# Widening the seven-product block scheme in both output projections from four to five of the eight contraction quads

A Trainium2 kernel in raw Bass, reviewed for correctness before it was run.

## The reference

~~~python
import jax, jax.numpy as jnp
from jax import lax
import numpy as np
D_MODEL = 2048
BATCH = 1
SEQ = 256
DEPTH = 2
HEAD_DIM = 128
N_SB_HEADS = D_MODEL // (2 * HEAD_DIM)
N_FOX_HEADS = D_MODEL // (2 * HEAD_DIM)
SB_WIDTH = N_SB_HEADS * HEAD_DIM
FOX_WIDTH = N_FOX_HEADS * HEAD_DIM
IN_WIDTH = 3 * SB_WIDTH + 3 * FOX_WIDTH + N_FOX_HEADS
N_MLA_HEADS = 16
Q_LORA_RANK = 512
KV_LORA_RANK = 512
QK_NOPE_DIM = 128
QK_ROPE_DIM = 64
QK_HEAD_DIM = QK_NOPE_DIM + QK_ROPE_DIM
V_HEAD_DIM = 128
DOWN_WIDTH = Q_LORA_RANK + KV_LORA_RANK + QK_ROPE_DIM
D_FF = 4 * D_MODEL
BLOCK_Q = 128
ROPE_THETA = 10000.0
EPS = 1e-6
FORGET_BIAS_CENTER = 3.0
N_EVEN = (DEPTH + 1) // 2
N_ODD = DEPTH // 2
kernel_name = "hybrid_stickbreak_fox_mla_sqrelu"
def rmsnorm(x, g):
    x32 = x.astype(jnp.float32)
    y = x32 * lax.rsqrt(jnp.mean(x32 * x32, axis=-1, keepdims=True) + EPS)
    return (y * g.astype(jnp.float32)).astype(x.dtype)
def to_heads(t, n_heads):
    b, s, _ = t.shape
    return t.reshape(b, s, n_heads, -1).transpose(0, 2, 1, 3)
def query_blocks(q):
    b, h, s, d = q.shape
    return q.reshape(b, h, s // BLOCK_Q, BLOCK_Q, d).transpose(2, 0, 1, 3, 4)
def merge_blocks(o):
    nb, b, h, bq, d = o.shape
    return o.transpose(1, 0, 3, 2, 4).reshape(b, nb * bq, h * d)
def stick_breaking_attention(q, k, v):
    s = q.shape[2]
    scale = q.shape[-1] ** -0.5
    key_pos = jnp.arange(s)
    def one_block(args):
        qb, q0 = args
        z = jnp.einsum('bhqd,bhkd->bhqk', qb, k,
                       preferred_element_type=jnp.float32) * scale
        q_pos = q0 + jnp.arange(BLOCK_Q)
        strict = key_pos[None, :] < q_pos[:, None]
        log_beta = jax.nn.log_sigmoid(z)
        log_one_minus = jnp.where(strict, jax.nn.log_sigmoid(-z), 0.0)
        suffix = lax.cumsum(log_one_minus, axis=3, reverse=True) - log_one_minus
        w = jnp.where(strict, jnp.exp(log_beta + suffix), 0.0)
        return jnp.einsum('bhqk,bhkd->bhqd', w.astype(v.dtype), v,
                          preferred_element_type=jnp.float32).astype(v.dtype)
    starts = jnp.arange(s // BLOCK_Q, dtype=jnp.int32) * BLOCK_Q
    return merge_blocks(lax.map(one_block, (query_blocks(q), starts)))
def causal_softmax_attention(q, k, v, log_decay_cum=None):
    s = q.shape[2]
    scale = q.shape[-1] ** -0.5
    key_pos = jnp.arange(s)
    def one_block(args):
        qb, q0 = args
        logits = jnp.einsum('bhqd,bhkd->bhqk', qb, k,
                            preferred_element_type=jnp.float32) * scale
        if log_decay_cum is not None:
            f_q = lax.dynamic_slice_in_dim(log_decay_cum, q0, BLOCK_Q, axis=2)
            logits = logits + f_q[..., :, None] - log_decay_cum[..., None, :]
        q_pos = q0 + jnp.arange(BLOCK_Q)
        causal = key_pos[None, :] <= q_pos[:, None]
        p = jax.nn.softmax(jnp.where(causal, logits, -jnp.inf), axis=-1)
        return jnp.einsum('bhqk,bhkd->bhqd', p.astype(v.dtype), v,
                          preferred_element_type=jnp.float32).astype(v.dtype)
    starts = jnp.arange(s // BLOCK_Q, dtype=jnp.int32) * BLOCK_Q
    return merge_blocks(lax.map(one_block, (query_blocks(q), starts)))
def apply_rope(t, positions):
    half = t.shape[-1] // 2
    inv_freq = ROPE_THETA ** (-jnp.arange(half, dtype=jnp.float32) / half)
    ang = positions.astype(jnp.float32)[:, None, :, None] * inv_freq
    cos, sin = jnp.cos(ang), jnp.sin(ang)
    t32 = t.astype(jnp.float32)
    t1, t2 = t32[..., :half], t32[..., half:]
    return jnp.concatenate([t1 * cos - t2 * sin, t2 * cos + t1 * sin], axis=-1).astype(t.dtype)
def sb_fox_mixer(h, w_in, b_f, fox_q_g, fox_k_g, w_o):
    proj = h @ w_in
    cuts = np.cumsum([SB_WIDTH] * 3 + [FOX_WIDTH] * 3)
    q_sb, k_sb, v_sb, q_fx, k_fx, v_fx, f_logit = jnp.split(proj, cuts, axis=-1)
    o_sb = stick_breaking_attention(to_heads(q_sb, N_SB_HEADS),
                                    to_heads(k_sb, N_SB_HEADS),
                                    to_heads(v_sb, N_SB_HEADS))
    log_f = jax.nn.log_sigmoid(f_logit.astype(jnp.float32) + b_f.astype(jnp.float32))
    log_f_cum = jnp.cumsum(log_f, axis=1).transpose(0, 2, 1)
    q_f = rmsnorm(to_heads(q_fx, N_FOX_HEADS), fox_q_g)
    k_f = rmsnorm(to_heads(k_fx, N_FOX_HEADS), fox_k_g)
    o_fx = causal_softmax_attention(q_f, k_f, to_heads(v_fx, N_FOX_HEADS), log_f_cum)
    return jnp.concatenate([o_sb, o_fx], axis=-1) @ w_o
def mla_mixer(h, positions, w_down, q_a_g, kv_a_g, w_uq, w_ukv, q_g, k_g, w_o):
    b, s, _ = h.shape
    down = h @ w_down
    c_q, c_kv, k_pe = jnp.split(down, [Q_LORA_RANK, Q_LORA_RANK + KV_LORA_RANK], axis=-1)
    c_q = rmsnorm(c_q, q_a_g)
    c_kv = rmsnorm(c_kv, kv_a_g)
    q = to_heads(c_q @ w_uq, N_MLA_HEADS)
    kv = to_heads(c_kv @ w_ukv, N_MLA_HEADS)
    k_nope, v = kv[..., :QK_NOPE_DIM], kv[..., QK_NOPE_DIM:]
    k_pe = jnp.broadcast_to(k_pe[:, None], (b, N_MLA_HEADS, s, QK_ROPE_DIM))
    k = jnp.concatenate([k_nope, k_pe], axis=-1)
    q = rmsnorm(q, q_g)
    k = rmsnorm(k, k_g)
    q = jnp.concatenate([q[..., :QK_NOPE_DIM], apply_rope(q[..., QK_NOPE_DIM:], positions)], axis=-1)
    k = jnp.concatenate([k[..., :QK_NOPE_DIM], apply_rope(k[..., QK_NOPE_DIM:], positions)], axis=-1)
    o = causal_softmax_attention(q, k, v)
    return o @ w_o
def squared_relu_mlp(h, w_up, w_down):
    a = jnp.square(jax.nn.relu(h @ w_up))
    return a @ w_down
def setup_inputs(seed: int = 0) -> dict:
    key = jax.random.key(seed)
    ks = jax.random.split(key, 24)
    def dense(k, shape, fan_in):
        return jax.random.normal(k, shape, jnp.float32) * (fan_in ** -0.5)
    def gain(k, shape):
        return 1.0 + 0.02 * jax.random.normal(k, shape, jnp.float32)
    x = jax.random.normal(ks[0], (BATCH, SEQ, D_MODEL), jnp.float32)
    offsets = jax.random.randint(ks[1], (BATCH, 1), 0, 2048, dtype=jnp.int32)
    positions = offsets + jnp.arange(SEQ, dtype=jnp.int32)[None, :]
    return {
        "x": x,
        "positions": positions,
        "ln_mix_g": gain(ks[2], (DEPTH, D_MODEL)),
        "ln_mlp_g": gain(ks[3], (DEPTH, D_MODEL)),
        "sf_w_in": dense(ks[4], (N_EVEN, D_MODEL, IN_WIDTH), D_MODEL),
        "sf_b_f": FORGET_BIAS_CENTER + 0.1 * jax.random.normal(ks[5], (N_EVEN, N_FOX_HEADS), jnp.float32),
        "fox_q_g": gain(ks[6], (N_EVEN, HEAD_DIM)),
        "fox_k_g": gain(ks[7], (N_EVEN, HEAD_DIM)),
        "sf_w_o": dense(ks[8], (N_EVEN, SB_WIDTH + FOX_WIDTH, D_MODEL), SB_WIDTH + FOX_WIDTH),
        "mla_w_down": dense(ks[9], (N_ODD, D_MODEL, DOWN_WIDTH), D_MODEL),
        "mla_q_a_g": gain(ks[10], (N_ODD, Q_LORA_RANK)),
        "mla_kv_a_g": gain(ks[11], (N_ODD, KV_LORA_RANK)),
        "mla_w_uq": dense(ks[12], (N_ODD, Q_LORA_RANK, N_MLA_HEADS * QK_HEAD_DIM), Q_LORA_RANK),
        "mla_w_ukv": dense(ks[13], (N_ODD, KV_LORA_RANK, N_MLA_HEADS * (QK_NOPE_DIM + V_HEAD_DIM)), KV_LORA_RANK),
        "mla_q_g": gain(ks[14], (N_ODD, QK_HEAD_DIM)),
        "mla_k_g": gain(ks[15], (N_ODD, QK_HEAD_DIM)),
        "mla_w_o": dense(ks[16], (N_ODD, N_MLA_HEADS * V_HEAD_DIM, D_MODEL), N_MLA_HEADS * V_HEAD_DIM),
        "mlp_w_up": dense(ks[17], (DEPTH, D_MODEL, D_FF), D_MODEL),
        "mlp_w_down": dense(ks[18], (DEPTH, D_FF, D_MODEL), D_FF),
    }
def reference(x, positions, ln_mix_g, ln_mlp_g, sf_w_in, sf_b_f, fox_q_g, fox_k_g, sf_w_o,
              mla_w_down, mla_q_a_g, mla_kv_a_g, mla_w_uq, mla_w_ukv, mla_q_g, mla_k_g,
              mla_w_o, mlp_w_up, mlp_w_down):
    for layer in range(DEPTH):
        i = layer // 2
        h = rmsnorm(x, ln_mix_g[layer])
        if layer % 2 == 0:
            x = x + sb_fox_mixer(h, sf_w_in[i], sf_b_f[i], fox_q_g[i], fox_k_g[i], sf_w_o[i])
        else:
            x = x + mla_mixer(h, positions, mla_w_down[i], mla_q_a_g[i], mla_kv_a_g[i],
                              mla_w_uq[i], mla_w_ukv[i], mla_q_g[i], mla_k_g[i], mla_w_o[i])
        h = rmsnorm(x, ln_mlp_g[layer])
        x = x + squared_relu_mlp(h, mlp_w_up[layer], mlp_w_down[layer])
    return x
_drawn_inputs = setup_inputs
def setup_inputs(seed=0):
    import zlib
    import numpy as np
    out = dict(_drawn_inputs(seed))
    spreads = {}
    factors = {'ln_mix_g': 3.981,
     'sf_b_f': 40.848,
     'fox_q_g': 8.0,
     'fox_k_g': 8.0,
     'mla_q_a_g': 8.0,
     'mla_kv_a_g': 8.0,
     'mla_q_g': 8.0,
     'mla_k_g': 8.0}
    for name, (base, spread) in spreads.items():
        noise = np.random.default_rng([zlib.crc32(name.encode()), seed]).standard_normal(out[name].shape)
        drawn = base * np.exp(spread * noise) if base else spread * noise
        out[name] = __import__('jax').numpy.asarray(drawn.astype(out[name].dtype))
    for name, factor in factors.items():
        out[name] = (out[name] * factor).astype(out[name].dtype)
    return out
~~~

## The kernel before

This version passed the check below.

Parts that the change does not touch are left out, as marked.

~~~python
from contextlib import ExitStack
import math
import numpy as np
import concourse.bass as bass
from concourse import mybir
F32 = mybir.dt.float32
F32R = mybir.dt.float32r
I32 = mybir.dt.int32
ALU = mybir.AluOpType
ACT = mybir.ActivationFunctionType
AX_X = mybir.AxisListType.X
P = 128
T = 256
TT = T // P
D = 2048
KT = D // P
HD = 128
NHG = 8
D_FF = 8192
NB = D_FF // D
RANK = 512
NOPE, ROPE = 128, 64
HALF = ROPE // 2
QKD = NOPE + ROPE
EPS = 1e-6
THETA = 10000.0
NEG = -1e30
SB_SCALE = HD ** -0.5
MLA_SCALE = QKD ** -0.5
N = 512
AHEAD = 4
SLOTS = 4
GROUPS = 4
CKV = (RANK + ROPE) // 2
def full(matrix, col, width=N, k_tiles=KT):
    return [(matrix, 4, 4 * P * l, col, width) for l in range(k_tiles // 4)]
def output_chunks(matrix):
    pairs = [load for both in zip(full(matrix, N), full(matrix, 2 * N)) for load in both]
    return [("o0", "cols", full(matrix, 0)), ("set", "set", pairs), ("o3", "cols", full(matrix, 3 * N))]
def plan_chunks():
    first = []
    for g in range(GROUPS):
        for j, what in enumerate("qkv"):
            col = (3 * (g // 2) + j) * NHG * HD + (g % 2) * N
            if what == "v" and g == 1:
                first.append(("v1a", "rows", full("w_in", col, N // 2)))
                first.append(("v1b", "rows", full("w_in_f", col + N // 2, N // 2 + NHG)))
            else:
                first.append((f"{what}{g}", "rows", full("w_in", col)))
    first += output_chunks("w_o")
    second = [("ckva", "rows", full("w_down", RANK, CKV)),
              ("ckvb", "rows", full("w_down", RANK + CKV, CKV)),
              ("cq", "rows", full("w_down", 0))]
    for g in range(8):
        second.append((f"ukv{g}", "rows", full("w_ukv", g * N, N, 4)))
        second.append((f"uq{g}", "rows", full("w_uq", g * 2 * QKD, 2 * QKD, 4)))
    return first, second + output_chunks("mla_w_o")
MIX0, MIX1 = plan_chunks()
FAST_QUADS = 0, 1, 3, 4, 6, 7
PLAIN_QUADS = 2, 5
OUT_FAST = 1, 3, 5, 7
OUT_PLAIN = 0, 2, 4, 6
OUT_SET = 4 * len(OUT_FAST) + 2 * len(OUT_PLAIN)
OUT_U = (2, 0, 3, 1), (1, 2, 3, 0)
U_BUFFER = 0, 1, 2, 3, 0, 1
BLOCK_PIECES = 32 + 8 + 4 * len(FAST_QUADS) + 2 * len(PLAIN_QUADS) + 8
def pieces_in(chunk):
    return OUT_SET if chunk[1] == "set" else 2 * len(chunk[2])
P_MIX0 = 0
P_MLP0 = sum(pieces_in(c) for c in MIX0)
P_MIX1 = P_MLP0 + NB * BLOCK_PIECES
P_MLP1 = P_MIX1 + sum(pieces_in(c) for c in MIX1)
P_END = P_MLP1 + NB * BLOCK_PIECES
L_MLP0 = sum(len(c[2]) for c in MIX0)
L_MIX1 = L_MLP0 + 32 * NB
L_MLP1 = L_MIX1 + sum(len(c[2]) for c in MIX1)
def block_base(layer, b0):
    return (P_MLP0, P_MLP1)[layer] + BLOCK_PIECES * b0
def block_load(layer, b0):
    return (L_MLP0, L_MLP1)[layer] + 32 * b0
def block_no(layer, b0):
    return (NB + 1) * layer + 1 + b0
def mixer_no(mixer):
    return (NB + 1) * mixer
def fast_before(no):
    return sum(len(OUT_FAST if i % (NB + 1) == 0 else FAST_QUADS) for i in range(no))
def out_quad(q):
    return sum(4 if p in OUT_FAST else 2 for p in range(q))
def pair_loads(layer, b0, l):
    first = block_load(layer, b0) + 20 + 2 * l
    return (first, first + 1) if first % SLOTS != SLOTS - 1 else (first + 1, first)
def block_plan(layer, b0):
    load = block_load(layer, b0)
    plan = [("raw", load + j // 2, j % 2) for j in range(40)]
    for q in range(8):
        one, two = pair_loads(layer, b0, q // 2)
        if q in FAST_QUADS:
            m = FAST_QUADS.index(q)
            plan += [("raw", one, q % 2), ("t13", m, 0), ("t24", m, 0), ("b22", two, q % 2)]
        else:
            plan += [("raw", one, q % 2), ("raw", two, q % 2)]
    return plan + [("raw", load + j // 2, j % 2) for j in range(56, 64)]
def summed_count(no, m):
    return 32 * (fast_before(no) // 2 + m // 2 + 1)
def stepped_count(no, m):
    return 2 * (fast_before(no) + m + 1)
def output_plan(load):
    plan = []
    for q in range(8):
        one, two = load + q // 2 * 2, load + q // 2 * 2 + 1
        plan += [("raw", one, q % 2)]
        if q in OUT_FAST:
            m = OUT_FAST.index(q)
            plan += [("t13", m, 0), ("t24", m, 0), ("b22", two, q % 2)]
        else:
            plan += [("raw", two, q % 2)]
    return plan
def quad_at(q):
    return 40 + sum(4 if p in FAST_QUADS else 2 for p in range(q))
def all_pieces():
    out, seen = {}, set()
    def put(n, kind, load, half, count=0):
        out[n] = (kind, load, half, kind in ("raw", "b22") and load not in seen, count)
        if kind in ("raw", "b22"):
            seen.add(load)
    def put_planned(n, no, plan):
        for i, (kind, load, half) in enumerate(plan):
            count = {"t13": summed_count(no, load), "t24": stepped_count(no, load)}.get(kind, 0)
            put(n + i, kind, load, half, count)
    for mixer, (chunks, n, load) in enumerate(((MIX0, P_MIX0, 0), (MIX1, P_MIX1, L_MIX1))):
        for chunk in chunks:
            if chunk[1] == "set":
                put_planned(n, mixer_no(mixer), output_plan(load))
            else:
                for j in range(2 * len(chunk[2])):
                    put(n + j, "raw", load + j // 2, j % 2)
            n += pieces_in(chunk)
            load += len(chunk[2])
    for layer in range(2):
        for b0 in range(NB):
            put_planned(block_base(layer, b0), block_no(layer, b0), block_plan(layer, b0))
    return out
PIECES = all_pieces()
LAST_OF = {PIECES[n][1]: n for n in sorted(PIECES) if PIECES[n][0] in ("raw", "b22")}
def pieces_of(chunks, start):
    out, n = {}, start
    for chunk in chunks:
        if chunk[1] != "set":
            for l, (_, kts, _, _, width) in enumerate(chunk[2]):
                out[n + 2 * l] = out[n + 2 * l + 1] = (kts // 2, width)
        n += pieces_in(chunk)
    return out
SHAPES = {**pieces_of(MIX0, P_MIX0), **pieces_of(MIX1, P_MIX1)}
# ... lines 154 to 161 left out
AT = AT0, AT1 = chunk_starts(MIX0, P_MIX0), chunk_starts(MIX1, P_MIX1)
ROWS0 = {c[0]: n for n, c in enumerate(x for x in MIX0 if x[1] == "rows")}
ROWS1 = {c[0]: n + len(ROWS0) for n, c in enumerate(x for x in MIX1 if x[1] == "rows")}
LATENT = {"ckva": (0, 0, CKV), "ckvb": (0, CKV, RANK - CKV), "cq": (1, 0, RANK)}
UP0, UP1 = 0, 4 * NB
ADDED_WO0, ADDED_MLP0, ADDED_WO1, ADDED_MLP1 = 0, 4, 4 + 4 * NB, 8 + 4 * NB
DOWN_BANK = (4, 6, 0, 2)
LAST_TURNS = tuple(quad_at(8) + j for j in (3, 5, 7))
LAST_TURN_BANK = 0, 4, 6
OUT_TURN_BANK = 2, 6, 2
GAIN_COL = (0, 32, 16, 48)
FIRST = KT // 2
HALVED = 3
NORM_ADDED = (0, ADDED_WO0, ADDED_MLP0 + 4 * (NB - 1), ADDED_WO1)
def rows_bank(no):
    return 2 * ((no if no < len(ROWS0) else no - len(ROWS0)) % 2)
def out_bank(c):
    return 2 * ((c + 1) % 2)
def up_set(c):
    return (c + 1) % 2
def plan_steps():
# ... lines 183 to 188 left out
    for g in range(GROUPS):
        for e in range(4 if g else 0):
            h = 4 * (g - 1) + e
            for what, j in (("scores", 0), ("probs", 2), ("out", 4)):
                at(in_group(g, 6 * e + j), (what, h))
        for t, p in enumerate((12, 14, 20, 22)):
            at(in_group(g, p), ("turn", 4 * g + t))
    o = AT0["o0"]
# ... lines 197 to 223 left out
            at(b[1] + (1 if g else 2), ("turn", k))
            at(b[1] + 2, ("turn", q))
            at(b[1] + 3, ("turn", ropes))
    for g in range(6):
        b = [AT1[f"ukv{g + i}"] if g + i < 8 else AT1["o0"] + 4 * (g + i - 8) for i in range(4)]
        h = 16 + 2 * g
        at(b[2] + 1, ("scores", h))
        at(b[2] + 2, ("scores", h + 1))
        at(b[2] + 3, ("probs", h))
        at(b[3], ("out", h), ("probs", h + 1))
        at(b[3] + 1, ("out", h + 1))
    o = AT1["o0"]
    at(o, ("scores", 28), ("turn", 37))
    at(o + 1, ("turn", 38), ("scores", 29))
    at(o + 2, ("turn", 39), ("probs", 28))
    at(o + 3, ("out", 28), ("probs", 29), ("scores", 30))
    at(o + 4, ("out", 29), ("probs", 30), ("scores", 31))
    at(o + 5, ("probs", 31), ("out", 30), ("out", 31))
    for at_ in (AT0, AT1):
        first, start, end = at_["o0"], at_["set"], at_["o3"]
        if at_ is AT0:
            sums, hi, lo = (1, 2, 4, 5), (2, 3, 5, 6), (4, 7, 8, 13)
        else:
            sums, hi, lo = (2, 3, 4, 5), (3, 4, 5, 6), (7, 11, 16, 22)
        for m, n in enumerate((first + 6, start + 1, start + 7, start + 13)):
            at(n, ("weight_sums", m))
        for i in range(4):
            at(first + sums[i], ("tokens", i))
            at(first + hi[i], ("tokens_hi", i))
            at(first + lo[i], ("tokens_lo", i))
        at(start + out_quad(7) - 1, ("join", 3))
        at(start + out_quad(7), ("join", 0))
        for i, parts in enumerate(((1,), (2, 3), (4, 5), (6, 7), (8, 9), (10, 11), (12,))):
            at(end - 2 + i, *(("combine", part) for part in parts))
        for c in range(3):
            at(end + 3 + 2 * c, ("turn_x", c))
    for at_, chunks in ((AT0, MIX0), (AT1, MIX1)):
        for name, kind, loads in chunks:
            if name == "q0":
                pass
            elif kind == "rows":
                at(at_[name] + 2 * len(loads) - 1, ("rows", name))
    at(AT1["ukv0"] - 1, ("latent_squares", 1))
    at(AT1["o0"] - 1, ("squares", "uq7"))
    for n in (AT0["o0"] - 1, AT0["o0"] + 5, AT1["o0"] - 1, AT1["o0"] + 5):
        at(n, ("split", 0))
    plan[AT1["o0"] - 1].sort(key=lambda step: ("turn", "rows", "probs", "squares", "split").index(step[0]))
    for n in [*range(P_MIX0, P_MLP0), *range(P_MIX1, P_MLP1)]:
# ... lines 272 to 280 left out
STEPS = plan_steps()
def steps_after(n):
    return STEPS.get(n, [])
def build(nc, x, positions, ln_mix_g, ln_mlp_g, sf_w_in, sf_b_f, fox_q_g, fox_k_g, sf_w_o,
# ... lines 285 to 288 left out
    with ExitStack() as ctx:
        def sb(name, shape, dt=F32):
            return ctx.enter_context(nc.sbuf_tensor(name, shape, dt))
        def sem(name):
            return ctx.enter_context(nc.semaphore(name))
        x_tok = sb("x_tok", [P, TT, D])
        with nc.sbuf_tensor("h_plain", [P, KT, 2, T], F32) as h_plain:
# ... lines 296 to 300 left out
        with nc.sbuf_tensor("sd_nat", [P, 4, 2, P], F32R) as sd_nat:
            pass
        nat = sb("nat", [P, 2, TT, N])
        with nc.sbuf_tensor("mix_r", [P, 8192], F32R) as mix_r:
            pass
        mix = sb("mix", [P, 8192])
        with nc.sbuf_tensor("heads_r", [P, 7, 3 * P], F32R) as heads_r:
            pass
        heads = sb("heads", [P, 7, 3 * P])
        with nc.sbuf_tensor("side_r", [P, 2, T], F32R) as side_r:
# ... lines 311 to 313 left out
        with nc.sbuf_tensor("sd_last", [P, 4, 2, P], F32R) as sd_last:
# ... lines 315 to 359 left out
        log_f4 = mix[:, 7680:7936].rearrange("p (s b n) -> p s b n", s=TT, b=4)
        pick = mix[:, 7936:7944]
        kpe = side[:, 0].rearrange("p (s n) -> p s n", s=TT)
        kpe_r = side[:, 1].rearrange("p (s n) -> p s n", s=TT)
        kpe_t = side[:, 2].rearrange("p (s n) -> p s n", s=TT)
        ang = heads[:, 2, 0:2 * TT * HALF].rearrange("p (w s n) -> p w s n", w=2, s=TT)
        trig_n = heads[:, 3, 0:TT * HALF].rearrange("p (s n) -> p s n", s=TT)
        trig = heads[:, 4, 0:2 * TT * HALF].rearrange("p (w s n) -> p w s n", w=2, s=TT)
        s_buf = nat[:, 0].rearrange("p s (k t) -> p (s k) t", t=T)
        y_buf = nat[:, 1].rearrange("p s (k t) -> p (s k) t", t=T)
        zm, e0, sp, w_t = (lambda b: heads[:, b], heads[:, 2], lambda b: heads[:, 3 + b], lambda b: heads[:, 5 + b])
        sp_hi, sp_lo = (lambda b: heads_r[:, 5 + b], lambda b: heads_r[:, 3 + b])
        heads_flat = heads[:].rearrange("p b n -> p (b n)")
        u_sum = [mix[:, 4096 + 1024 * i:5120 + 1024 * i].rearrange("p (i n) -> p i n", i=2) for i in range(4)]
        v_sum = [heads_flat[:, 1024 * i:1024 * (i + 1)].rearrange("p (i n) -> p i n", i=2) for i in range(2)]
        a_sum = heads_flat[:, 2048:2560].rearrange("p (i t) -> p i t", i=4)
        c_sum = mix[:, 6144:8192].rearrange("p (i n) -> p i n", i=4)
        def sd_of(i):
            return sd[:, i] if i < 4 else (sd_last, sd_nat)[i - 4][:]
        def out_sd(i):
            return h[:, 2 * i:2 * i + 2].rearrange("p k s t -> p (k s t)").rearrange("p (q s t) -> p q s t", q=4, s=2)
        out_y = h_plain[:, 8]
        out_sum = [h_plain[:, 9 + i].rearrange("p s t -> p (s t)").rearrange("p (i t) -> p i t", i=4) for i in range(4)]
        def out_on_pool(n):
            return 16 <= n < 30
        def latent_tile(k):
            return a[:, 12 + k] if k < 4 else h[:, k]
        psum = ctx.enter_context(nc.psum_tensor("psum", [P, 8, N], F32))
        SCORES, PROBS, OUT, TURN = psum[:, 4], psum[:, 5], psum[:, 6], psum[:, 7]
        X1, X2, X3, X4, X5, X6, X7, X8 = X = [psum[:, b] for b in (2, 6, 4, 7, 0, 5, 1, 3)]
        OUT_X = [psum[:, b] for b in (0, 6, 4, 5, 2, 7, 3, 1)]
        def turn_bank(t):
            return SCORES if t == 16 else TURN
        def head_bank(n):
            return TURN if n % 16 >= 12 and n % 2 else OUT
        raw_loaded = [sem(f"raw_loaded{i}") for i in range(SLOTS)]
        x_loaded = [sem(f"x_loaded{s}") for s in range(FIRST)]
        first_turned, first_hi, first_split = sem("first_turned"), sem("first_hi"), sem("first_split")
        first_loaded = [sem(f"first_loaded{i}") for i in range(HALVED)]
        gain0_loaded = sem("gain0_loaded")
        pos_loaded, gains_loaded, vecs_loaded = sem("pos_loaded"), sem("gains_loaded"), sem("vecs_loaded")
        hi_done, lo_done = sem("hi_done"), sem("lo_done")
        f_loaded = [sem(f"f_loaded{i}") for i in range(SLOTS)]
        pieces_used = sem("pieces_used")
# ... lines 404 to 441 left out
        def raw_piece(n):
# ... lines 443 to 447 left out
            if kind[0] == "t":
                if kind == "t13":
                    mixer = next((i for i, p in enumerate((P_MLP0, P_MLP1)) if AT[i]["set"] <= n < p), None)
                    pair = u_sum[(U_BUFFER if mixer is None else OUT_U[mixer])[load]]
                else:
                    pair = v_sum[load % 2]
# ... lines 454 to 463 left out
        def _(sp_):
            def free_slot(load, extra=0):
                if load >= SLOTS:
                    sp_.wait_ge(lo_done, LAST_OF[load - SLOTS] + 1 + extra)
                    if not isinstance(extra, int):
                        sp_.nop()
# ... lines 470 to 518 left out
            def mlp(layer):
                for b0 in range(NB):
                    mlp_block(layer, b0)
            def load_x(s):
# ... lines 523 to 529 left out
            mlp(1)
            final = ADDED_MLP1 + 4 * (NB - 1)
            for c in range(3):
                cols = slice(c * N, (c + 1) * N)
# ... lines 534 to 542 left out
        def _(pool):
# ... lines 544 to 555 left out
                               pattern=[[-1, P]], channel_multiplier=1)
            pool.affine_select(out=tri_le[:], in_=ones[:], compare_op=ALU.is_ge, fill=0.0, base=0,
                               pattern=[[1, P]], channel_multiplier=-1)
            for c in (0, 2 * P):
                pool.affine_select(out=sb_mask[:, c:c + P], in_=sb_mask[:, c:c + P], compare_op=ALU.is_gt,
                                   fill=NEG, base=0, pattern=[[1, P]], channel_multiplier=-1)
                last = pool.affine_select(out=sm_mask[:, c:c + P], in_=sm_mask[:, c:c + P], compare_op=ALU.is_ge,
                                          fill=NEG, base=0, pattern=[[-1, P]], channel_multiplier=1)
            last.then_inc(consts, 1)
            pool.wait_ge(consts, 2)
            pool.tensor_copy(ones_r, ones)
            pool.tensor_copy(ge_r, tri_ge).then_inc(consts, 1)
            def blocks(w, row, q):
                first, second = (slice(row + (2 * q + k) * P, row + (2 * q + k + 1) * P) for k in range(2))
                return w[first, N:2 * N], w[first, 2 * N:3 * N], w[second, 2 * N:3 * N]
            def u_blocks(layer, b0, m):
                return blocks(mlp_w_down[layer], b0 * D, FAST_QUADS[m])
            def fetch_u(u, which, b):
                pool.dma_start(u[:, 0], b[0]).then_inc(u_loaded[which], 16)
                pool.dma_start(u[:, 1], b[2]).then_inc(u_loaded[which], 16)
            def out_load(mixer, m):
                fetch_u(u_sum[OUT_U[mixer][m]], m % 2, blocks((sf_w_o, mla_w_o)[mixer][0], 0, OUT_FAST[m]))
            def out_add(mixer, m):
                count = summed_count(mixer_no(mixer), m)
                pool.wait_ge(u_loaded[m % 2], count)
                u = u_sum[OUT_U[mixer][m]]
                _, b12, _ = blocks((sf_w_o, mla_w_o)[mixer][0], 0, OUT_FAST[m])
                for i in range(2):
                    pool.dma_start(u[:, i], b12, accum_op=ALU.add).then_inc(u_summed[m % 2], 16)
            pool.wait_ge(cum_ready, 1)
            for n in range(NHG):
                if n >= 2:
                    pool.wait_ge(scores_done, NHG + n - 1)
                if n == 6:
                    pool.wait_ge(squared, 4)
                    out_load(0, 0)
                pool.tensor_scalar(side_r[:, n % 2], cum_j, pick[:, n:n + 1], None, ALU.mult).then_inc(decay_ready, 1)
            pool.wait_ge(out_done, 12)
            out_load(0, 1)
            out_add(0, 0)
            out_add(0, 1)
            pool.wait_ge(decay_ready, NHG)
            pool.wait_ge(scores_done, 16)
            out_load(0, 2)
            pool.wait_ge(out_done, 16)
            out_load(0, 3)
            out_add(0, 2)
            out_add(0, 3)
            def u_load(layer, b0, m):
                base = block_base(layer, b0)
                if m >= 4:
                    pool.wait_ge(lo_done, base + quad_at(FAST_QUADS[m - 4]) + 2)
                elif b0 == 0:
                    pool.wait_ge(lo_done, base + 8)
                elif m < 2:
                    pool.wait_ge(lo_done, base - BLOCK_PIECES + quad_at(FAST_QUADS[m + 4]) + 2)
                else:
                    pool.wait_ge(x_added, (ADDED_MLP0, ADDED_MLP1)[layer] + 4 * (b0 - 1) + 3)
                u = u_sum[U_BUFFER[m]]
                fetch_u(u, m % 2, u_blocks(layer, b0, m))
            def u_add(layer, b0, m):
                pool.wait_ge(u_loaded[m % 2], summed_count(block_no(layer, b0), m))
                u = u_sum[U_BUFFER[m]]
                _, b12, _ = u_blocks(layer, b0, m)
                for i in range(2):
                    pool.dma_start(u[:, i], b12, accum_op=ALU.add).then_inc(u_summed[m % 2], 16)
            def neighbour_sums(layer):
                for b0 in range(NB):
                    for m in (0, 2, 4):
                        u_load(layer, b0, m)
# ... lines 626 to 656 left out
                                   rk.broadcast_to([P, TT, 2, ROPE]), ALU.mult)
                pool.tensor_tensor(q_rot[:, 0], q_rot[:, 0], rq.broadcast_to([P, TT, 2, ROPE]), ALU.mult)\
                    .then_inc(q_roped, 1)
                pool.wait_ge(q_roped, g + 1)
                if g >= 2:
                    split_out(16 + 2 * (g - 2))
                    split_out(16 + 2 * (g - 2) + 1)
            pool.wait_ge(out_done, 28)
            out_load(1, 0)
            pool.wait_ge(turned, 39)
            out_load(1, 1)
            split_out(28)
            out_add(1, 0)
            split_out(29)
            out_add(1, 1)
            pool.wait_ge(turned, 40)
            out_load(1, 2)
            pool.wait_ge(out_done, 32)
            out_load(1, 3)
            out_add(1, 2)
            out_add(1, 3)
            neighbour_sums(1)
        @block.scalar
        def _(act):
            own_steps = [0]
            def own(ins):
                own_steps[0] += 1
                ins.then_inc(act_step, 1)
                act.wait_ge(act_step, own_steps[0])
            def split_hi(n):
                kind, load, half, first, count = PIECES[n]
                if load < HALVED and kind == "raw":
                    act.wait_ge((raw_loaded if half else first_loaded)[load], 16)
                elif first:
                    act.wait_ge(raw_loaded[load % SLOTS], 16 * (load // SLOTS + 1))
                    if AT0["v1b"] <= n < AT0["q2"]:
                        act.wait_ge(f_loaded[load % SLOTS], 16)
                elif count:
                    act.wait_ge(u_summed[load % 2] if kind == "t13" else t_step, count)
                if n >= SLOTS:
                    act.wait_ge(pieces_used, n - SLOTS + 1)
                nc.scalar.copy(half_piece(n, 0), raw_piece(n)).then_inc(hi_done, 1)
            powers = [0]
# ... lines 700 to 773 left out
            def wide_rows(name, last_piece, no):
                act.wait_ge(pieces_used, last_piece + 1)
                act.wait_ge(r_ready, 1 + (no >= len(ROWS0)))
                banks = [psum[:, rows_bank(no) + tt] for tt in range(TT)]
                if name[:3] == "ukv":
# ... lines 779 to 868 left out
            def out_tokens_hi(mixer, i):
                made = fast_before(mixer_no(mixer)) + i
                act.wait_ge(a_step, 4 * made + 4)
                nc.scalar.copy(out_sd(i)[:, :, 0], out_sum[i]).then_inc(sd_hi, 1)
            def join(mixer, slot, n):
                act.wait_ge(pieces_used, n + 1)
                act.wait_ge(lo_done, AT[mixer]["set"] + out_quad(OUT_FAST[2]) + 2)
                nc.scalar.copy(c_sum[:, slot], OUT_X[0 if slot == 0 else 7]).then_inc(joint_copied, 1)
            def run_mixer(mixer, chunks, start, rows_no, norm):
# ... lines 878 to 924 left out
            def token_sums_hi(no, i):
                act.wait_ge(a_step, 4 * (fast_before(no) + i) + 4)
                nc.scalar.copy(sd_of(i)[:, :, 0], a_sum).then_inc(sd_hi, 1)
            def mlp_block(layer, b0):
# ... lines 929 to 941 left out
                for j in range(32, BLOCK_PIECES):
# ... lines 943 to 946 left out
                    for at, slot, bank in ((quad_at(7) - 1, 3, X8), (quad_at(7), 0, X1)):
                        if j == at:
                            act.wait_ge(pieces_used, base + at + 1)
                            act.wait_ge(lo_done, base + quad_at(FAST_QUADS[3]) + 2)
                            nc.scalar.copy(c_sum[:, slot], bank).then_inc(joint_copied, 1)
                    if layer == 0 and b0 == NB - 1 and j in LAST_TURNS:
                        turned_x(2, LAST_TURNS.index(j), LAST_TURN_BANK[LAST_TURNS.index(j)])
            def mlp(layer):
                for b0 in range(NB):
                    mlp_block(layer, b0)
            run_mixer(0, MIX0, P_MIX0, ROWS0, 1)
# ... lines 958 to 961 left out
        def _(dve):
# ... lines 963 to 968 left out
            def split_lo(n):
                dve.wait_ge(hi_done, n + 1)
                v.tensor_tensor(half_piece(n, 1), raw_piece(n), half_piece(n, 0).bitcast(F32), ALU.subtract)\
                 .then_inc(lo_done, 1)
            stats = [0]
            def power(m, inv_count):
# ... lines 975 to 1178 left out
            def out_weight_sums(mixer, m):
                no, q = mixer_no(mixer), OUT_FAST[m]
                one = (L_MLP0, L_MLP1)[mixer] - 12 + q // 2 * 2
                half_sums(one, q % 2, u_sum[OUT_U[mixer][m]], no, m)
            def out_tokens(mixer, i):
                made = fast_before(mixer_no(mixer)) + i
                k0 = 2 * OUT_FAST[i]
                if i == 0:
                    dve.wait_ge(pieces_used, AT[mixer]["o0"])
                dve.wait_ge(out_ready, 16 * mixer + k0 + 2)
                own(v.tensor_tensor(out_y, a[:, k0:k0 + 2, 0].bitcast(F32), a[:, k0:k0 + 2, 1].bitcast(F32), ALU.add))
                four_sums(out_sum[i], out_y, made)
            def out_tokens_lo(mixer, i):
                dve.wait_ge(sd_hi, fast_before(mixer_no(mixer)) + i + 1)
                v.tensor_tensor(out_sd(i)[:, :, 1], out_sum[i], out_sd(i)[:, :, 0].bitcast(F32), ALU.subtract)\
                 .then_inc(sd_ready, 1)
            def run_mixer(mixer, chunks, start, rows_no, norm):
                n = start
                for name, kind, loads in chunks:
                    for j in range(pieces_in((name, kind, loads))):
                        fill = any(what == "scores" for what, _ in steps_after(n))
                        if kind == "cols" and j == 2 * len(loads) - 1:
                            c = int(name[1])
                            dve.wait_ge(pieces_used, n + 1)
# ... lines 1203 to 1209 left out
                        for what, arg in steps:
# ... lines 1211 to 1230 left out
                            elif what == "combine":
                                combine(mixer_no(mixer), arg, AT[mixer]["set"] + out_quad(7), OUT_X, plain_add)
                            elif what == "first_x":
                                first_x(arg)
# ... lines 1235 to 1259 left out
            def weight_sums(layer, b0, m):
                q = FAST_QUADS[m]
                one, _ = pair_loads(layer, b0, q // 2)
                half_sums(one, q % 2, u_sum[U_BUFFER[m]], block_no(layer, b0), m)
# ... lines 1264 to 1271 left out
            def token_sums(no, i):
                made = fast_before(no) + i
                if made:
                    dve.wait_ge(sd_ready, made)
                k0 = 2 * (FAST_QUADS[i] % 2)
                four_sums(a_sum, y_buf[:, k0:k0 + 2], made)
            def four_sums(sums, y, made):
                y11, y21, y12, y22 = (y[:, k, tt * P:(tt + 1) * P] for k in range(2) for tt in range(TT))
                v.tensor_tensor(sums[:, 0], y21, y22, ALU.subtract).then_inc(a_step, 1)
                v.tensor_tensor(sums[:, 2], y21, y11, ALU.subtract).then_inc(a_step, 1)
                dve.wait_ge(a_step, 4 * made + 1)
                v.tensor_tensor(sums[:, 1], y11, sums[:, 0], ALU.subtract).then_inc(a_step, 1)
                dve.wait_ge(a_step, 4 * made + 3)
                v.tensor_tensor(sums[:, 3], y12, sums[:, 1], ALU.subtract).then_inc(a_step, 1)
            def token_sums_lo(no, i):
                dve.wait_ge(sd_hi, fast_before(no) + i + 1)
                v.tensor_tensor(sd_of(i)[:, :, 1], a_sum, sd_of(i)[:, :, 0].bitcast(F32), ALU.subtract)                 .then_inc(sd_ready, 1)
            def add_x(tt, c, src):
# ... lines 1290 to 1332 left out
            def mlp_block(layer, b0):
                base, no = block_base(layer, b0), block_no(layer, b0)
                up0 = (UP0, UP1)[layer] + 4 * b0
                for c in range(4):
# ... lines 1337 to 1358 left out
                    token_sums(no, c + 1 if c else 0)
                sums = {34: 0, 37: 1, quad_at(2) - 3: 2, quad_at(3) - 1: 3, quad_at(5) - 2: 4, quad_at(6) - 1: 5}
                end = quad_at(8)
                joined = {end - 2: (1,), end - 1: (2, 3), end: (4, 5), end + 1: (6, 7), end + 2: (8, 9),
                          end + 3: (10, 11), end + 4: (12,)}
                ends = {39: 0, BLOCK_PIECES - 1: 3}
                for j in range(32, BLOCK_PIECES):
                    if j in ends:
                        c = ends[j]
                        final = layer == 1 and b0 == NB - 1 and c == 3
                        for tt in range(TT):
                            if final and tt == 0:
# ... lines 1371 to 1382 left out
                    if j == 35:
                        token_sums_lo(no, 5)
                    if j in sums:
                        weight_sums(layer, b0, sums[j])
                    for step in joined.get(j, ()):
# ... lines 1388 to 1400 left out
        def _(pe):
# ... lines 1402 to 1428 left out
            def first_piece(bank0):
# ... lines 1430 to 1437 left out
                for k in range(2):
                    for tt in range(TT):
                        mm(psum[:, bank0 + tt], h[:, k, 1, tt * P:(tt + 1) * P], hi[:, k], start=False, stop=False)
                pe.wait_ge(lo_done, 1)
                for k in range(2):
                    for tt in range(TT):
# ... lines 1444 to 1488 left out
            def other_gains():
                pe.wait_ge(gains_loaded, 16 * len(gain_rows))
                pe.wait_ge(first_split, FIRST)
                nc.tensor.transpose(psum[:, 7, 0:44], gain_in[1], ident[0:44, 0:44]).then_inc(gains_turned, 1)
# ... lines 1493 to 1602 left out
            def out_fast(mixer, n, q, added):
                first, last, i = q == OUT_FAST[0], q == OUT_FAST[-1], OUT_FAST.index(q)
                pe.wait_ge(sd_ready, fast_before(mixer_no(mixer)) + i + 1)
                s1, s2, s3, s4 = (tuple(out_sd(i)[:, j, s] for s in range(2)) for j in range(4))
                X1, X2, X3, X4, X5, X6, X7, _ = OUT_X
                begun = X2, X3, X4
                for i, parts in enumerate((((X1, tokens(2 * q, 0), 0), (X2, tokens(2 * q + 1, 0), 1)),
                                           ((X5, s1, 0), (X7, s3, 1)),
                                           ((X6, s2, 0), (X4, tokens(2 * q + 1, 1), 1)),
                                           ((X3, s4, 0),))):
                    pe.wait_ge(lo_done, n + i + 1)
                    if first and i == 1:
                        pe.wait_ge(x_added, added)
# ... lines 1616 to 1619 left out
            def out_plain(n, q):
                first, last = q == OUT_PLAIN[0], q == OUT_PLAIN[-1]
                _, X2, X3, X4, _, _, _, X8 = OUT_X
                for i, banks in enumerate(((X2, X4), (X3, X8))):
                    pe.wait_ge(lo_done, n + i + 1)
                    for half in range(2):
                        for tt in range(TT):
# ... lines 1627 to 1638 left out
            def run_mixer(mixer, chunks, start, rows_no, splits0, heads0, norm):
                n = start
                for name, kind, loads in chunks:
# ... lines 1642 to 1659 left out
                    else:
                        c = int(name[1])
                        if c == 0:
                            pe.wait_ge(rows_read, (len(ROWS0) if heads0 == 0 else len(ROWS0) + len(ROWS1)) - 1)
                        else:
                            pe.wait_ge(joint_copied, 2 * mixer_no(mixer) + 2)
                    for j in range(count):
                        kts, _ = shape_of(n)
                        if n == 0:
# ... lines 1669 to 1671 left out
                            continue
                        pe.wait_ge(lo_done, n + 1)
                        if kind == "cols":
                            if c == 0:
# ... lines 1676 to 1713 left out
            def fast_quad(n, q, added):
# ... lines 1715 to 1717 left out
                for i, parts in enumerate((((X1, tokens(2 * q, 0), 0), (X2, tokens(2 * q + 1, 0), 1)),
                                           ((X5, s1, 0), (X7, s3, 1)),
                                           ((X6, s2, 0), (X4, tokens(2 * q + 1, 1), 1)),
                                           ((X3, s4, 0),))):
                    pe.wait_ge(lo_done, n + i + 1)
                    if first and i == 2:
                        pe.wait_ge(x_added, added)
# ... lines 1725 to 1727 left out
            def plain_quad(n, q):
                first, last = q == PLAIN_QUADS[0], q == PLAIN_QUADS[-1]
                for i, banks in enumerate(((X2, X4), (X3, X8))):
                    pe.wait_ge(lo_done, n + i + 1)
                    for half in range(2):
                        for tt in range(TT):
# ... lines 1734 to 1736 left out
            def mlp_block(layer, b0):
# ... lines 1738 to 1741 left out
                for c in range(4):
# ... lines 1743 to 1746 left out
                    for j in range(8):
                        n = base + 8 * c + j
                        pe.wait_ge(lo_done, n + 1)
                        if b0 == 0 and c == 0:
                            pe.wait_ge(split_done, splits0 - 4 + max(2, j // 2 + 1))
# ... lines 1752 to 1756 left out
                for c in (0, 3):
                    if c == 0:
                        pe.wait_ge(cols_read, up0 + 3)
                    else:
                        pe.wait_ge(cols_read, up0 + 4)
                        for q in range(8):
                            if q in FAST_QUADS:
                                pe.wait_ge(sd_ready, fast_before(no) + FAST_QUADS.index(q) + 1)
                                fast_quad(base + quad_at(q), q, added0 + 1)
                            else:
                                plain_quad(base + quad_at(q), q)
                        pe.wait_ge(joint_copied, 2 * no + 2)
                    for j in range(8):
                        n = base + (32, quad_at(8))[c == 3] + j
                        pe.wait_ge(lo_done, n + 1)
                        if c == 0:
                            pe.wait_ge(split_done, splits0 + j // 2 + 1)
# ... lines 1774 to 1792 left out
_INS = ["x", "positions", "ln_mix_g", "ln_mlp_g", "sf_w_in", "sf_b_f", "fox_q_g", "fox_k_g", "sf_w_o",
        "mla_w_down", "mla_q_a_g", "mla_kv_a_g", "mla_w_uq", "mla_w_ukv", "mla_q_g", "mla_k_g",
        "mla_w_o", "mlp_w_up", "mlp_w_down"]
def kernel(**inputs):
# ... lines 1797 to 1802 left out
    for name in _INS:
        arr = _np.ascontiguousarray(inputs[name])
        arrays[f"in_{name}"] = arr
        args.append(nc.dram_tensor(f"in_{name}", arr.shape, _mybir.dt.from_np(arr.dtype), kind="ExternalInput").ap())
    out = nc.dram_tensor("out_x", (1, T, D), F32, kind="ExternalOutput").ap()
# ... lines 1808 to 1811 left out
~~~

## The change

The change moves one more quad of the middle columns of `w_o` and `mla_w_o` from the plain eight-product path to the fast seven-product path, so each output set has five fast and three plain quads. The fifth quad's weight sum reuses a `u_sum` buffer that an earlier quad has finished with, and the token sums get a fifth slot in the idle `h` tiles. Semaphore targets now count each parity separately, since a mixer contributes three even and two odd sums. The steps that form weight and token sums are respaced to suit the new piece order.

~~~diff
--- before.py
+++ after.py
@@ -57,12 +57,13 @@
     return first, second + output_chunks("mla_w_o")
 MIX0, MIX1 = plan_chunks()
 FAST_QUADS = 0, 1, 3, 4, 6, 7
 PLAIN_QUADS = 2, 5
-OUT_FAST = 1, 3, 5, 7
-OUT_PLAIN = 0, 2, 4, 6
+OUT_FAST = 1, 3, 4, 6, 7
+OUT_PLAIN = 0, 2, 5
 OUT_SET = 4 * len(OUT_FAST) + 2 * len(OUT_PLAIN)
-OUT_U = (2, 0, 3, 1), (1, 2, 3, 0)
+OUT_U = (2, 0, 3, 1, 0), (1, 2, 3, 0, 1)
+OUT_U_SHARED = 1, 0
 U_BUFFER = 0, 1, 2, 3, 0, 1
 BLOCK_PIECES = 32 + 8 + 4 * len(FAST_QUADS) + 2 * len(PLAIN_QUADS) + 8
 def pieces_in(chunk):
     return OUT_SET if chunk[1] == "set" else 2 * len(chunk[2])
@@ -100,9 +101,10 @@
         else:
             plan += [("raw", one, q % 2), ("raw", two, q % 2)]
     return plan + [("raw", load + j // 2, j % 2) for j in range(56, 64)]
 def summed_count(no, m):
-    return 32 * (fast_before(no) // 2 + m // 2 + 1)
+    of_kind = [len((OUT_FAST if i % (NB + 1) == 0 else FAST_QUADS)[m % 2::2]) for i in range(no)]
+    return 32 * (sum(of_kind) + m // 2 + 1)
 def stepped_count(no, m):
     return 2 * (fast_before(no) + m + 1)
 def output_plan(load):
     plan = []
@@ -241,14 +243,14 @@
     at(o + 5, ("probs", 31), ("out", 30), ("out", 31))
     for at_ in (AT0, AT1):
         first, start, end = at_["o0"], at_["set"], at_["o3"]
         if at_ is AT0:
-            sums, hi, lo = (1, 2, 4, 5), (2, 3, 5, 6), (4, 7, 8, 13)
+            sums, hi, lo = (1, 2, 4, 5, 7), (2, 3, 5, 6, 8), (4, 7, 8, 13, 18)
         else:
-            sums, hi, lo = (2, 3, 4, 5), (3, 4, 5, 6), (7, 11, 16, 22)
-        for m, n in enumerate((first + 6, start + 1, start + 7, start + 13)):
+            sums, hi, lo = (2, 3, 4, 5, 7), (3, 4, 5, 6, 8), (6, 9, 13, 18, 22)
+        for m, n in enumerate((first + 6, start + 1, start + 6, start + 12, start + 16)):
             at(n, ("weight_sums", m))
-        for i in range(4):
+        for i in range(len(OUT_FAST)):
             at(first + sums[i], ("tokens", i))
             at(first + hi[i], ("tokens_hi", i))
             at(first + lo[i], ("tokens_lo", i))
         at(start + out_quad(7) - 1, ("join", 3))
@@ -377,10 +379,10 @@
         def sd_of(i):
             return sd[:, i] if i < 4 else (sd_last, sd_nat)[i - 4][:]
         def out_sd(i):
             return h[:, 2 * i:2 * i + 2].rearrange("p k s t -> p (k s t)").rearrange("p (q s t) -> p q s t", q=4, s=2)
-        out_y = h_plain[:, 8]
-        out_sum = [h_plain[:, 9 + i].rearrange("p s t -> p (s t)").rearrange("p (i t) -> p i t", i=4) for i in range(4)]
+        out_y = h_plain[:, 10]
+        out_sum = [h_plain[:, 11 + i].rearrange("p s t -> p (s t)").rearrange("p (i t) -> p i t", i=4) for i in range(5)]
         def out_on_pool(n):
             return 16 <= n < 30
         def latent_tile(k):
             return a[:, 12 + k] if k < 4 else h[:, k]
@@ -573,8 +575,10 @@
             def fetch_u(u, which, b):
                 pool.dma_start(u[:, 0], b[0]).then_inc(u_loaded[which], 16)
                 pool.dma_start(u[:, 1], b[2]).then_inc(u_loaded[which], 16)
             def out_load(mixer, m):
+                if m == 4:
+                    pool.wait_ge(lo_done, AT[mixer]["set"] + out_quad(OUT_FAST[OUT_U_SHARED[mixer]]) + 2)
                 fetch_u(u_sum[OUT_U[mixer][m]], m % 2, blocks((sf_w_o, mla_w_o)[mixer][0], 0, OUT_FAST[m]))
             def out_add(mixer, m):
                 count = summed_count(mixer_no(mixer), m)
                 pool.wait_ge(u_loaded[m % 2], count)
@@ -600,8 +604,10 @@
             pool.wait_ge(out_done, 16)
             out_load(0, 3)
             out_add(0, 2)
             out_add(0, 3)
+            out_load(0, 4)
+            out_add(0, 4)
             def u_load(layer, b0, m):
                 base = block_base(layer, b0)
                 if m >= 4:
                     pool.wait_ge(lo_done, base + quad_at(FAST_QUADS[m - 4]) + 2)
@@ -674,8 +680,10 @@
             pool.wait_ge(out_done, 32)
             out_load(1, 3)
             out_add(1, 2)
             out_add(1, 3)
+            out_load(1, 4)
+            out_add(1, 4)
             neighbour_sums(1)
         @block.scalar
         def _(act):
             own_steps = [0]
~~~

## The check

The check is the build for the chip, then a run in the instruction-level simulator with its race detector on. The run must end, and the outputs must be finite and agree with the reference within bounds. The ways it can end:

A. it passes
B. a data race: two accesses to the same memory (SBUF, PSUM or DRAM) that nothing orders, a PSUM bank conflict among them
C. a semaphore race: a wait that different increments can meet, or an increment or clear that is not ordered with a wait and can change what the wait sees
D. deadlock or hang: instructions wait on each other for ever, whether the build finds the cycle, the simulator stops, or the run times out
E. NaN or inf turns up in an output or on the way
F. wrong values: finite, but they differ from the reference by more than the check allows
G. a read of memory that was never written or still holds another tile's data, or an access out of bounds
H. the build refuses the kernel: no space, an operand or instruction that the hardware rules do not allow, or a check of the builder such as low-precision accumulation
I. the chip stops the program with an error

## The review, before the run

**Piece numbering.** `OUT_SET` becomes 5·4 + 3·2 = 26. Quads start at 0, 2, 6, 8, 12, 16, 18, 22. The t13 pieces sit at set+3, 9, 13, 19, 23 and the t24 pieces at set+4, 10, 14, 20, 24. `P_*`, `LAST_OF` and `PIECES` are all derived from this. Quad 0 is still plain and first, and quad 7 is still fast and last, so the visible `first`/`last` tests and `end - 2` = `out_quad(7) + 2` keep their meaning.

**Parity counts.** `u_loaded` and `u_summed` are indexed by `m % 2`. A mixer now adds 3·32 to the even one and 2·32 to the odd one; an MLP block adds 96 to each. `[m % 2::2]` gives exactly that. For block 1, m=0 waits for 128 and m=1 for 96, which is correct. `stepped_count`, `sd_ready`, `sd_hi` and `a_step` use `fast_before`, which now gives 5 per mixer.

**Reused u buffer.** Mixer 0's m=4 takes buffer 0 from m=1; mixer 1's takes buffer 1 from m=0. `OUT_U_SHARED = 1, 0` matches. The Pool wait is `lo_done` ≥ set+10 or set+4, just past that t13 piece. `split_lo` waits for `hi_done`, so the ACT read is covered too. The DVE weight sum that reads the buffer comes earlier in DVE order. The next writer, `u_load(0, 0, 0)`, waits for `base + 8`.

**Overlapping adds on one semaphore.** In mixer 1, m=4 may be added before DVE has waited for m=2. The m=0/m=2 pair already had this pattern on the same Pool queue, with an intervening `u_loaded` wait, and the earlier version passed.

**c_sum over buffers 2 and 3.** Their last user is m=2 in both mixers. `join` waits for `out_quad(OUT_FAST[2]) + 2` = 14, just past t13 at 13. X8 is complete after quad 5, before the join at set+21.

**v_sum.** Buffer 0 is rewritten at set+6 after t24 at set+4, and at set+16 after set+14. Buffer 1 is rewritten at set+12 after set+10.

**Raw slots.** m=2, 3, 4 read loads +4, +6, +6 at set+6, 12, 16. Those loads are released to SP at `lo_done` set+3 and set+9. Their last pieces are set+16 and set+22, so no slot is refilled too early.

**Deadlock.** With four half slots, DVE can split up to piece set+oq+3, at step set+oq−1, while PE stands at a quad starting at oq. `tokens_lo` falls at set−4, −1, 0, 5, 10 in mixer 0 and set−2, 1, 5, 10, 14 in mixer 1, against quad starts 2, 8, 12, 18, 22. m=4's weight sum at set+16 needs a load released by set+10 at the latest. `tokens_hi(4)` follows `tokens(4)` by one piece. No cycle appears.

**Weaker early wait.** `tokens(3)` formerly waited for all sixteen heads at first+5; that wait is now in `tokens(4)` at first+7. `weight_sums(0)` at first+6 overwrites `heads`. The low half of a non-Pool head must be subtracted from PSUM. Pool cannot read PSUM, so DVE should do it, and it should precede the old all-heads wait. That ordering should survive.

**out_ready at 30.** In mixer 1, heads 28 and 29 come from Pool, while 30 and 31 do not. DVE now waits for 30, so the last two increments must not overtake Pool's. PE should need the same threshold at piece 6 of o0, but that code is not shown.

**h tiles.** `out_sd` now covers h 0–9, `out_y` tile 10, `out_sum` tiles 11–15, with no overlap. Row matmuls are finished by `dve.wait_ge(pieces_used, AT[mixer]["o0"])`. `turn_x` should rewrite h only after PE has used the sums. Tiles 13–15 are new here. The visible waits suggest mixer 1 keeps its attention data in `mix`, but the hidden views could use them.

**Numerics.** The MLP already runs six of eight quads this way, so five adds little error.

The place deserving least trust is h tiles 13–15 together with the `out_ready` ≥ 30 wait in mixer 1.

A 0.64, B 0.13, C 0.05, D 0.07, E 0.01, F 0.06, G 0.02, H 0.01, I 0.01
Forecast: A

## The result

The version failed with a data race.

~~~text
RaceCondition: Single-core race (core 0)
WRITE(h_plain) without proper synchronization with prior op READ(h_plain) which is DVE instruction #366, but this WRITE is only synchronized with DVE instructions through #365.
Prior Instruction I-5315 : DVE TensorTensor wait:S[a_step]>=11 out=[dt.float32@h_plain_set+7040:[[8192, 128], [1, 128]]] in=[dt.float32@h_plain_set+5376:[[8192, 128], [1, 128]], dt.float32@h_plain_set+6784:[[8192, 128], [1, 128]]] op=AluOpType.subtract  update:S[a_step]++1
Current Instruction I-5321 : DVE TensorTensor wait:S[out_ready]>=14 out=[dt.float32@h_plain_set+5120:[[8192, 128], [1, 512]]] in=[dt.float32@a_set+6144:[[8192, 128], [512, 2], [1, 256]], dt.float32@a_set+6400:[[8192, 128], [512, 2], [1, 256]]] op=AluOpType.add  update:S[dve_step]++1
~~~

## The repair

A later version passed the same check. Against the failing version:

~~~diff
--- before.py
+++ after.py
@@ -1185,19 +1185,21 @@
                     v.tensor_tensor(a[:, n % KT, 1], head_bank(n)[:, 0:T], a[:, n % KT, 0].bitcast(F32), ALU.subtract)\
                      .then_inc(out_ready, 1)
             def out_weight_sums(mixer, m):
                 no, q = mixer_no(mixer), OUT_FAST[m]
                 one = (L_MLP0, L_MLP1)[mixer] - 12 + q // 2 * 2
                 half_sums(one, q % 2, u_sum[OUT_U[mixer][m]], no, m)
             def out_tokens(mixer, i):
                 made = fast_before(mixer_no(mixer)) + i
                 k0 = 2 * OUT_FAST[i]
-                if i == 0:
+                if i:
+                    dve.wait_ge(a_step, 4 * made)
+                else:
                     dve.wait_ge(pieces_used, AT[mixer]["o0"])
                 dve.wait_ge(out_ready, 16 * mixer + k0 + 2)
                 own(v.tensor_tensor(out_y, a[:, k0:k0 + 2, 0].bitcast(F32), a[:, k0:k0 + 2, 1].bitcast(F32), ALU.add))
                 four_sums(out_sum[i], out_y, made)
             def out_tokens_lo(mixer, i):
                 dve.wait_ge(sd_hi, fast_before(mixer_no(mixer)) + i + 1)
                 v.tensor_tensor(out_sd(i)[:, :, 1], out_sum[i], out_sd(i)[:, :, 0].bitcast(F32), ALU.subtract)\
                  .then_inc(sd_ready, 1)
             def run_mixer(mixer, chunks, start, rows_no, norm):
~~~

## Why

**The message, decoded.** `out_y` is one buffer, `h_plain[:, 10]`, which starts at element 5120. Every call of `out_tokens` in a mixer writes it and then reads it in `four_sums`.

The prior instruction writes 7040. That is `out_sum[2]` at tile 13 (13·512 = 6656) plus 3·128, so `sums[:, 3]`. It reads 5376 = 5120 + 256, which is `y12`, and 6784, which is `sums[:, 1]`. It is the last line of `four_sums`, `v.tensor_tensor(sums[:, 3], y12, sums[:, 1], ALU.subtract)`, for `made` = 2. Its wait agrees: 4·2 + 3 = 11.

The current instruction writes all 512 elements from 5120. It waits for `out_ready` ≥ 14 = 2·6 + 2, with `OUT_FAST[3]` = 6. So it is the `own(v.tensor_tensor(out_y, ...` line of mixer 0, i = 3.

**Why nothing orders the two.** The four subtractions for `made` = 2 raise `a_step` to 9, 10, 11 and 12. DVE's last wait in `four_sums` is for 11, which covers the `sums[:, 1]` subtraction and fits the message's limit of #365. The `sums[:, 3]` subtraction, #366, raises `a_step` to 12, and no later DVE wait covers that before the next write.

`own`, as its printed ACT copy shows (DVE's copy is left out), waits after the instruction it is given, so not before the new `out_y` write. The indirect route through `sd_hi` is too late: ACT's `tokens_hi(2)` waits for `a_step` ≥ 12, but DVE's `tokens_lo(2)` stands at first+8, while `tokens(3)` stands at first+5. The lo step at first+4 is `tokens_lo(0)`, which only reaches back to `a_step` = 4.

**What the change did.** For mixer 0, `tokens(2)` and `tokens(3)` were already at first+4 and first+5, and the first four `lo` places are the same. `out_y` was one reused buffer before as well. What changed for this pair is the wait in `dve.wait_ge(out_ready, 16 * mixer + k0 + 2)`: `OUT_FAST[3]` went from 7 to 6, so the threshold fell from 16 to 14.

In mixer 0 no head is on Pool (`16 <= n < 30`), and the visible `.then_inc(out_ready, 1)` sits on a DVE subtraction. Waiting for 16 therefore meant waiting on DVE's own head-15 instruction. If that instruction stood after `tokens(2)` in DVE order, the wait also covered #366's counterpart. This is inferred from what stayed the same; the order of DVE's steps inside these pieces is in lines left out.

**The repair.** The cure is `if i:` with `dve.wait_ge(a_step, 4 * made)`. For i = 3 in mixer 0 it waits for 12, which is exactly the completion of the previous call's last subtraction. In general 4·`made` equals the earlier call's 4·`made` + 4, so the call's four reads of `out_y` are complete before the next write.

It is a true ordering of write after read. It cannot deadlock, because the awaited increments come from DVE instructions already issued. The `else` branch keeps the old `pieces_used` wait for i = 0. The printed repair has no other changed line, so the buffer table, `summed_count`, the new tile positions and the respaced steps all stand.

**Not settled.** The tool stopped at its first report. Whether mixer 1, where the same wait fell from 32 to 30, would have raced too is not run. What ordered the other pairs of `out_tokens` calls is not visible either.

## On a chip

Nothing shown establishes harm on a chip. The Trainium skill's page "VectorE: DVE Perf Modes" measures stale data for a same-engine read after write with no semaphore, but this is a write after a read, which it does not measure. It describes a drain after each operation, but adds that the drain is not a data-visibility fence and that a next operation that is not held starts earlier. The repair's wait orders the two whichever way the hardware behaves.

## The review in hindsight

The review came within a step of the cause and forecast A, with 0.13 on B. Under "Weaker early wait" it noted that "`tokens(3)` formerly waited for all sixteen heads at first+5; that wait is now in `tokens(4)` at first+7". There it asked only what that wait had protected in `heads`, and ended with "That ordering should survive."

It did not ask what else the old wait might have ordered on DVE itself. For the h tiles it wrote "`out_sd` now covers h 0–9, `out_y` tile 10, `out_sum` tiles 11–15, with no overlap". That checks space between buffers but not reuse of `out_y` from one call to the next.

Visible code would have pointed to it. `out_y` has one copy, `four_sums` ends on an increment whose last preceding wait is 4·made + 3, and `tokens_lo(2)` at first+8 comes after `tokens(3)` at first+5. With the `out_ready` wait weakened, no visible wait before the second write plainly covers that subtraction; whether a step in the lines left out does cannot be read.

The checks of parity counts, the shared u buffer and piece numbering were consistent with the later version's pass: the repair left those lines alone.

## What to carry to other kernels

When a change lowers a semaphore threshold, list every access the old threshold ordered, including earlier instructions of the waiting engine itself, and not only the data the wait is named for. For a scratch buffer rewritten on each call, find the wait that covers the last read of the previous call. A chain on VectorE whose final instruction's increment VectorE itself has not yet waited for leaves that read uncovered for VectorE's next write until a later wait on VectorE reaches it or an explicit drain stands between, and here the race detector did not count program order on VectorE as ordering.
